# A change to a kernel

A Trainium2 kernel in raw Bass. Each change is traced through the code before it is run; then its result is given, and at the end why.

## The inputs

From the reference program:

~~~python
D_MODEL = 1024
BATCH = 1
SEQ = 256
DEPTH = 2
HEAD_DIM = 64
BLOCK = 128
A_Q_HEADS = 8
A_KV_HEADS = 2
A_WINDOW = 128
B_Q_HEADS = 8
B_KV_HEADS = 2
CMP_LEN = 32
CMP_STRIDE = 16
CMP_HIDDEN = 128
SLC_LEN = 64
N_SLC = 16
N_LOCAL_SLC = 2
B_WINDOW = 512
D_FF = 2816
CONV_WIDTH = 3
ROPE_THETA = 10000.0
EPS = 1e-6
TINY = 1e-30
A_WIDTH = A_Q_HEADS * HEAD_DIM
A_KV_WIDTH = A_KV_HEADS * HEAD_DIM
B_WIDTH = B_Q_HEADS * HEAD_DIM
B_KV_WIDTH = B_KV_HEADS * HEAD_DIM
N_NSA_GATES = 3 * B_Q_HEADS
IN_SIZES = (A_WIDTH, A_KV_WIDTH, A_KV_WIDTH,
            B_WIDTH, B_KV_WIDTH, B_KV_WIDTH, B_KV_WIDTH, B_KV_WIDTH, B_KV_WIDTH, B_KV_WIDTH,
            N_NSA_GATES, D_MODEL, D_MODEL)
IN_COLS = sum(IN_SIZES)
MIX_WIDTH = D_MODEL
ATTN_HEADS = 8
ATTN_HEAD_DIM = 64
ATTN_DIM = ATTN_HEADS * ATTN_HEAD_DIM
CONV_DIM = D_MODEL // 4
POOL_WINDOWS = (2, 4, 8, 16)
N_POOL_GROUPS = len(POOL_WINDOWS)
POOL_DIM = D_MODEL // 4
POOL_GD = POOL_DIM // N_POOL_GROUPS
Q_BLOCK = 128
def setup_inputs(seed=0):
    out = dict(first_inputs(seed))
    for name, value in second_inputs(seed + 1).items():
        if name != "x":
            out[name + "_2"] = value
    return out
def setup_inputs(seed=0):
    import zlib
    import numpy as np
    out = dict(_drawn_inputs(seed))
    spreads = {}
    factors = {'cmp_b1': 4.194, 'ffn_conv_b': 3.927, 'pool_scale_2': 4.378}
    for name, (base, spread) in spreads.items():
        noise = np.random.default_rng([zlib.crc32(name.encode()), seed]).standard_normal(out[name].shape)
        drawn = base * np.exp(spread * noise) if base else spread * noise
        out[name] = __import__('jax').numpy.asarray(drawn.astype(out[name].dtype))
    for name, factor in factors.items():
        out[name] = (out[name] * factor).astype(out[name].dtype)
    return out
~~~

## The kernel

This version passes the check below. Parts that the changes do not touch are left out, as marked.

~~~python
from contextlib import ExitStack
import numpy as np
import concourse.bass as bass
from concourse import mybir
F32 = mybir.dt.float32
F32R = mybir.dt.float32r
I32 = mybir.dt.int32
ALU = mybir.AluOpType
ACT = mybir.ActivationFunctionType
AX_X = mybir.AxisListType.X
ds = bass.ds
P = 128
S = 256
D = 1024
KD = D // P
DEPTH = 2
FF = 2816
KF = FF // P
HD = 64
# ... lines 20 to 22 left out
SCALE = HD ** -0.5
# ... lines 24 to 26 left out
RING, RAW = 4, 3
# ... lines 28 to 120 left out
PLAN = Plan()
PANELS = [0, 1, 2, 3, 4, 5, 9, 8, 7, 6]
# ... lines 123 to 131 left out
def build(nc, a, out):
# ... lines 133 to 143 left out
    hsA = sb("hsA", [P, KD, 2 * S], F32R)[0]
# ... lines 145 to 203 left out
    U2 = ws("U2", [P, 20, S])
    V2 = ws("V2", [P, 2, 512])
# ... lines 206 to 217 left out
    bank = [ctx.enter_context(nc.psum_tensor(f"bank{n}", [P, 512], F32)) for n in range(8)]
# ... lines 219 to 221 left out
    ident = C("ident")
    B1, PSC, CV2 = 0, 4, 8
    def sem(name):
        return ctx.enter_context(nc.semaphore(name))
# ... lines 226 to 232 left out
    sum_ready, low_ready, tile_out, pass_done = sem("sum_ready"), sem("low_ready"), sem("tile_out"), sem("pass_done")
# ... lines 234 to 241 left out
    vt_ready, vt_out = sem("vt_ready"), sem("vt_out")
# ... lines 243 to 252 left out
    stick_in = sem("stick_in")
# ... lines 254 to 260 left out
    def slot_free(eng, c):
        if c >= RING:
            kind, n = PLAN.free[c - RING]
            eng.wait_ge(sum_ready if kind == "sum" else pass_done, n)
# ... lines 265 to 303 left out
        return bank[EXTRA[t] if t in EXTRA else PLACED.get(t, t % 4)]
# ... lines 305 to 327 left out
    def _(sp):
# ... lines 329 to 354 left out
        def gate(L, j, c):
# ... lines 356 to 366 left out
        for L, p in enumerate(PLAN.one):
# ... lines 368 to 385 left out
            for kind, x, c, _ in p["branch"]:
                if kind == "gate":
                    gate(L, x, c)
                else:
                    d = raw[:, c % RAW, :].rearrange("p (b k n) -> p b k n", b=2, n=256)
                    load(c, [(d[:, b], a[nm][L, :, x * 256:x * 256 + 256].rearrange("(k p) n -> p k n", p=P))
                             for b, nm in enumerate(("w_branch_a", "w_branch_b"))])
            token_major(p["out"], a["w_out"][L])
            for j, (c, _) in enumerate(p["up"]):
# ... lines 395 to 398 left out
        for L, p in enumerate(PLAN.two):
            n = 2 * DEPTH + 3 * L
            def ffn(f, n_):
                for j, (c, _) in enumerate(p["up"][f]):
                    two(c, [a[nm][L, f, :, j * P:j * P + P] for nm in ("ffn_w_gate_2", "ffn_w_up_2")])
                    if j == 6:
                        gains(n_)
                token_major(p["down"][f], a["ffn_w_down_2"][L, f])
            ffn(0, n + 1)
            for s, (c, _) in enumerate(p["in"]):
                panel(c, a["w_in_2"][L], PANELS[s] * 256)
# ... lines 410 to 418 left out
    def _(act):
        seq = Seq(act, act_seq)
        cut, squares = [0], [0]
        def f(out_, in_, func, **kw):
            if func == ACT.Copy:
                return nc.scalar.activation(out_, in_, func, **kw)
            kw.setdefault("bias", 0.0)
            kw.setdefault("scale", 1.0)
            return nc.scalar.activation(out_, in_, func, **kw)
        def split_to(c, part=1):
            while cut[0] < min(2 * c + part + 1, 2 * PLAN.chunks):
                c_, part_ = cut[0] // 2, cut[0] % 2
                cut[0] += 1
                if part_ == 0:
                    act.wait_ge(landed[c_ % RAW], 32 * (c_ // RAW) + 32)
                    slot_free(act, c_)
                x, y = parts(c_)[part_]
                f(whi[c_ % RING][:, x:y], raw[:, c_ % RAW, x:y], ACT.Copy).then_inc(whi_ready, 1)
        def low_copy(t, n=S, scale=1.0):
            act.wait_ge(sum_ready, t + 1)
            if t in EXTRA:
                act.wait_ge(tile_out, t - 3)
            f(low[:, t % 4, 0:n], tile_bank(t)[:, n:2 * n], ACT.Copy, scale=scale).then_inc(low_ready, 1)
# ... lines 442 to 452 left out
        def rsqrt(n, th, which, factor):
# ... lines 454 to 456 left out
            seq.link(f(ns[:, th, k + 3:k + 4], ns[:, th, k + 1:k + 2], ACT.Ln, scale=factor / D, bias=ns[:, th, k + 2:k + 3]))
            f(ns[:, th, k + 3:k + 4], ns[:, th, k + 3:k + 4], ACT.Exp, scale=-0.5).then_inc(r_ready, 1)
        def norm(n, next_c):
            for th in range(2):
# ... lines 461 to 463 left out
                if th:
                    split_to(next_c + 1)
# ... lines 466 to 473 left out
                split_to(next_c)
                high(n, th)
                if th == 0:
                    split_to(next_c + 1, 0)
        def high(n, th):
            for dh in range(2):
                act.wait_ge(ht_ready, h_at(n, th, dh))
                hT = y_bank(th, dh)[:, :].rearrange("p (k t) -> p k t", t=P)
                f(hsA[:, 4 * dh:4 * dh + 4, th * P:th * P + P], hT, ACT.Copy).then_inc(hi_ready, 1)
        def token_major(n, tiles):
            stage = STAGES[n - 1]
            steps = len(stage["groups"])
            for i in range(steps - stage["skew"] + 1):
                split_to(stage["c"] + i + 3)
                if i == min(steps // 2, steps - stage["skew"]):
                    act.preload_act_table_set("natural_log_exp_and_others")
                    act.wait_ge(tile_out, tiles)
# ... lines 491 to 495 left out
        for th in range(2):
# ... lines 497 to 500 left out
            if th == 0:
                high(0, 0)
                split_to(0)
        split_to(1)
        high(0, 1)
        split_to(2)
        for t in range(2):
            low_copy(t)
        act.wait_ge(angles_ready, 1)
        f(sinT[:, :], ang[:, 3, :], ACT.Sin)
        f(cosT[:, :], ang[:, 3, :], ACT.Sin, scale=0.5).then_inc(tables_ready, 1)
        for L, p in enumerate(PLAN.one):
            n0, t0 = 2 * L, p["in"][0][1]
            in_cs = [c for c, _ in p["in"]] + [p[k][n][0] for n in range(2) for k in ("early", "cmp")]
            for c in range(12):
                early = L == 0 and c < 4
                if not early:
                    split_to(in_cs[c] + 3)
                if c in (7, 8):
                    n = c - 7
                    act.wait_ge(cmp_in, 2 * L + n + 1)
                    f(RH[:, n, :, 0:30], PB[:, n, 0:480].rearrange("p (k c) -> p k c", c=30), ACT.Copy).then_inc(cmp_hi, 1)
                if c in (9, 11):
                    low_copy(p["cmp"][c // 2 - 4][1], n=30)
                else:
                    t = p["early"][c // 2 - 4][1] if c > 7 else t0 + 2 * c
                    if t:
                        low_copy(t)
                        low_copy(t + 1)
                if early:
                    split_to(in_cs[c] + 3)
                if c == 3 and L == 0:
                    act.wait_ge(wg_in, 16 * DEPTH)
                    f(wgs[:, :, :, 0:24], wg[:, :, :, :], ACT.Copy).then_inc(wg_hi, 1)
                if c == 4:
                    act.wait_ge(gates_part, L + 1)
                    f(GS[:, :], bank[4][0:48, :], ACT.Copy).then_inc(gates_copied, 1)
                if c == 6:
                    act.wait_ge(gates_sum, L + 1)
                    f(gates[:, :, :], bank[4][:, 0:48].rearrange("p (b n) -> p b n", n=24), ACT.Sigmoid).then_inc(gates_ready, 1)
                if c == 4:
                    act.wait_ge(params_ready, 1)
                    for h in range(2):
                        ins = f(w2cur[:, h, :], w2all[:, L, 0, :], ACT.Copy)
                    ins.then_inc(cur_ready, 1)
                for n, (t, place) in enumerate(KEYS):
                    if t // 2 + 1 == c:
                        act.wait_ge(rope_done, 11 * L + ROPE.index(t) + 1)
                        f(KSW[HD:P, n, :], U1[0:HD, place, :], ACT.Copy)
                        f(KSW[0:HD, n, :], U1[HD:P, place, :], ACT.Copy).then_inc(kswap_done, 1)
                for n, t in enumerate(VALS):
                    if t // 2 + 1 == c:
                        act.wait_ge(vt_ready, 3 * L + n + 1)
                        f(V1[:, n, :, :], bank[5][:, 0:S].rearrange("p (b k) -> p b k", k=P), ACT.Copy).then_inc(vt_out, 1)
                if c in (9, 11):
                    n = c // 2 - 4
                    act.wait_ge(tile_out, p["cmp"][n][1] + 1)
# ... lines 558 to 560 left out
            low_copy(third)
            act.wait_ge(cmp_kv, L + 1)
            act.wait_ge(rope_done, 11 * L + len(ROPE))
            f(KC[:, :], bank[6][:, 0:30], ACT.Copy)
            f(VC[0:N_CMP, :, :], bank[6][0:N_CMP, P:2 * P].rearrange("p (g d) -> p g d", g=2), ACT.Copy).then_inc(cmp_kv_out, 1)
            split_to(p["early"][3][0] + 2)
            low_copy(third + 1)
            act.wait_ge(cmp_x, L + 1)
            f(PC[:, :, :, 0:N_CMP], PC[:, :, :, 0:N_CMP], ACT.Exp, scale=SCALE).then_inc(cmp_e, 1)
            done = len(MAPS) * L
            for i in range(len(MAPS) + SKEW + 3):
                if i in (1, 2):
                    low_copy(fourth + i - 1)
                if i in (2, 3):
                    for n in (2 * i - 4, 2 * i - 3):
                        act.wait_ge(cmp_t, 4 * L + n + 1)
                        f(PCT[0:N_CMP, n, :], bank[6 + n % 2][0:N_CMP, :], ACT.Copy).then_inc(cmp_t_out, 1)
                m = i - SKEW - 2
                if m == len(MAPS) - 1:
                    low_copy(p["fill"])
                if m in LAST_MAP:
# ... lines 582 to 584 left out
                    f(dst(0), src, ACT.Copy).then_inc(o_hi, 1)
                m = i - SKEW
                if m == len(MAPS) + 1:
                    low_copy(p["fill"] + 1)
                    split_to(p["early"][3][0] + 3)
                if 0 <= m < len(MAPS):
# ... lines 591 to 593 left out
                    f(PT[:, m % 2, :], bank[6 + m % 2][:, :], ACT.Copy).then_inc(pt_out, 1)
                if i < len(MAPS):
# ... lines 596 to 602 left out
                    for x in range(nh):
                        p_ = PB[:, i % RINGP, x * keys:(x + 1) * keys]
                        ins = f(p_, p_, ACT.Exp, bias=s_[:, 0, x:x + 1], scale=-1.0, accum_out=s_[:, 1, x:x + 1])
                    ins.then_inc(exp_ready, 1)
                if m == len(MAPS) - 1:
                    split_to(p["early"][3][0] + 3, 0)
# ... lines 609 to 611 left out
                    f(g_[:, n, :], g_[:, n, :], ACT.Sigmoid).then_inc(sg_ready, 1)
            for j in range(EARLY):
                if 0 < j < 3:
                    low_copy(p["fill"] + 1 + j)
                if j == 0:
                    act.wait_ge(tile_out, fourth + 2)
                sigmoids(j)
            def mixed_hi(x):
                for m in range(2):
                    j = 2 * x + m
# ... lines 622 to 632 stand in the diff
                    sigmoids(x)
                if n_ and p["branch"][n_ - 1][0] == "mix":
                    mixed_hi(p["branch"][n_ - 1][1])
            mixed_hi(3)
            nxt = token_major(n0 + 1, p["up"][0][1])
            norm(n0 + 1, nxt)
            act.preload_act_table_set("gelu_apprx_tanh_and_others")
            for j, (c, t) in enumerate(p["up"]):
                s = j % 2
                for n in range(2):
                    low_copy(t + n)
                    split_to(c + 3, n)
# ... lines 645 to 648 left out
                for n in range(2):
                    act.wait_ge(tile_out, t + n + 1)
# ... lines 651 to 653 left out
                    f(CB[:, s, n, :], UB[:, s, n, 2:S + 2], ACT.Identity,
                      scale=convT[:, 2, k:k + 1], bias=convT[:, 3, k:k + 1]).then_inc(c0_ready, 1)
            act.wait_ge(conv_ready, 44 * L + 2 * KF)
            f(CB[:, 1, 0, :], CB[:, 1, 0, :], ACT.Gelu_apprx_tanh).then_inc(act_ready, 1)
            nxt = token_major(n0 + 2, p["up"][-1][1] + 2)
            norm(n0 + 2, nxt)
        for L, p in enumerate(PLAN.two):
            n0 = 2 * DEPTH + 3 * L
            def ffn(k, n_):
                hid0 = KF * (DEPTH + 2 * L + k)
                act.preload_act_table_set("silu_and_others")
                for j, (c, t) in enumerate(p["up"][k]):
                    for n in range(2):
                        low_copy(t + n)
                    split_to(c + 3, 0)
                    act.wait_ge(tile_out, t + 1)
                    if j >= 2:
                        act.wait_ge(hid_ready, hid0 + j - 1)
                    f(CB[:, j % 2, 0, :], UB[:, j % 2, 0, 2:S + 2], ACT.Silu).then_inc(act_ready, 1)
                    split_to(c + 3, 1)
                nxt = token_major(n_, p["up"][k][-1][1] + 2)
                norm(n_, nxt)
            ffn(0, n0 + 1)
            if L == 0:
                f(identR[:, :], ident, ACT.Copy)
# ... lines 679 to 693 stand in the diff
                seq.link(f(s_, s_, ACT.Exp))
                f(s_, s_, ACT.Ln, bias=col[:, 1:2]).then_inc(ln_ready, 1)
            def sticks(h):
                act.wait_ge(cum_ready, 8 * L + h + 1)
                f(AB[:, h % 4, :], z_bank(h)[:, 0:384], ACT.Exp).then_inc(ab_ready, 1)
# ... lines 699 to 708 stand in the diff
            for h in (6, 7):
                sticks(h)
            for s in (2, 3):
                heads_hi(s)
            nxt = token_major(n0 + 2, p["up"][1][0][1])
            norm(n0 + 2, nxt)
            ffn(1, n0 + 3)
    @block.vector
    def _(dve):
        seq = Seq(dve, dve_seq)
        v = nc.vector
        cut = [0]
        def split_to(c, part=1):
            while cut[0] < min(2 * c + part + 1, 2 * PLAN.chunks):
                c_, part_ = cut[0] // 2, cut[0] % 2
                cut[0] += 1
                dve.wait_ge(whi_ready, cut[0])
                x, y = parts(c_)[part_]
                v.tensor_tensor(wlo[c_ % RING][:, x:y], raw[:, c_ % RAW, x:y], whi[c_ % RING][:, x:y].bitcast(F32), ALU.subtract)\
                    .then_inc(wlo_ready, 1)
        def tile_sum(t, dst, n=S, scale=1.0):
            b = t % 4
            dve.wait_ge(low_ready, t + 1)
            if scale == 1.0:
                v.tensor_tensor(dst, tile_bank(t)[:, 0:n], low[:, b, 0:n], ALU.add).then_inc(tile_out, 1)
            else:
                v.scalar_tensor_tensor(dst, tile_bank(t)[:, 0:n], scale, low[:, b, 0:n], ALU.mult, ALU.add).then_inc(tile_out, 1)
# ... lines 736 to 748 left out
        def norm(n, next_c):
            for th in range(2):
# ... lines 751 to 764 left out
                if th == 0:
                    split_to(next_c)
                lower(n, th)
            if n < LAST:
                split_to(next_c + 1)
        def scaled(n, th):
# ... lines 771 to 775 left out
            for dh in range(2):
                v.scalar_tensor_tensor(H[:, th, half(dh)], X[:, th, half(dh)], ns[:, th, 7:8],
                                       G2[:, half(dh)] if n else bank[6 + dh][:, :], ALU.mult, ALU.mult).then_inc(h_ready, 1)
        def lower(n, th):
            for dh in range(2):
                dve.wait_ge(hi_ready, h_at(n, th, dh))
                hi = hsA[:, 4 * dh:4 * dh + 4, th * P:th * P + P]
                v.tensor_tensor(hsA[:, 4 * dh:4 * dh + 4, S + th * P:S + th * P + P],
                                y_bank(th, dh)[:, :].rearrange("p (k t) -> p k t", t=P), hi.bitcast(F32), ALU.subtract)\
                    .then_inc(hs_ready, 1)
        def token_major(n):
            stage = STAGES[n - 1]
            steps = len(stage["groups"])
            for i in range(steps - stage["skew"] + 1):
                split_to(stage["c"] + i + 3)
# ... lines 791 to 814 left out
        split_to(0, 0)
        bias(0, 1, 1, 1.0)
        scaled(0, 1)
        split_to(0)
        turns()
        lower(0, 1)
        split_to(1)
        reduced(3)
        for t in range(2):
            tile_sum(t, U1[:, PLACE[t], :])
        split_to(2)
# ... lines 826 to 828 left out
        def parameters():
            dve.wait_ge(rows_t, 1)
            v.tensor_copy(vecT[:, :], bank[5][:, 0:20])
            for k in range(3):
                v.tensor_copy(convT[:, k, :], bank[5][:, (1 + k) * P:(1 + k) * P + 88])
            v.tensor_copy(convT[:, 3, :], bank[4][:, S:S + 88])
            seq.link(v.tensor_copy(posT[:, :], bank[4][:, S + P:S + 2 * P]))
# ... lines 836 to 838 left out
        for L, p in enumerate(PLAN.one):
            n0, t0 = 2 * L, p["in"][0][1]
            in_cs = [c for c, _ in p["in"]] + [p[k][n][0] for n in range(2) for k in ("early", "cmp")]
            def rope(r):
# ... lines 843 to 845 left out
                v.tensor_tensor(tm[:, r % 2, :], bank[6 + r % 2][:, 0:S], sinT[:, :], ALU.mult).then_inc(swap_used, 1)
# ... lines 847 to 849 left out
            def cmp_build(n):
                dve.wait_ge(tile_out, t0 + 10 + n + 1)
# ... lines 852 to 866 left out
            for c in range(12):
                early = L == 0 and c < 4
                if not early:
                    split_to(in_cs[c] + 3)
                if c in (7, 8):
                    cmp_lo(c - 7)
                if c < 8:
                    for t in (2 * c, 2 * c + 1):
                        if t0 + t >= 2:
                            tile_sum(t0 + t, U1[:, PLACE[t], :])
                elif c in (8, 10):
                    j = c // 2 - 4
                    for n in range(2):
                        tile_sum(p["early"][j][1] + n, gate_place(j)[:, n, :])
                else:
                    tile_sum(p["cmp"][c // 2 - 4][1], HC[:, c // 2 - 4, :], n=30)
# ... lines 883 to 888 left out
                for r, t in enumerate(ROPE):
                    if t // 2 + 1 == c:
                        rope(r)
                if early:
                    split_to(in_cs[c] + 3)
# ... lines 894 to 896 left out
            tile_sum(third, gate_place(2)[:, 0, :])
            split_to(p["early"][3][0] + 2)
            tile_sum(third + 1, gate_place(2)[:, 1, :])
            dve.wait_ge(gates_ready, L + 1)
            dve.wait_ge(cmp_z, L + 1)
            z = [bank[7 - 2 * par][:, 0:P].rearrange("p (b h c) -> p b h c", b=2, h=4) for par in range(2)]
# ... lines 903 to 914 left out
            gate = gates[:, :, :].rearrange("p b (h n) -> p (b h) n", n=3)
            def cmp_normalize():
# ... lines 917 to 920 left out
                seq.link(v.tensor_tensor(stc[:, 3, :], stc[:, 2, :], gate[:, :, 0], ALU.mult))
                v.tensor_tensor(rowsP, rowsP, per_row(3), ALU.mult).then_inc(cmp_p, 1)
            done = len(MAPS) * L
            for i in range(len(MAPS) + SKEW + 3):
                if i == 1:
                    cmp_normalize()
                if i in (2, 3):
                    tile_sum(fourth + i - 2, gate_place(3)[:, i - 2, :])
                if i < len(MAPS):
# ... lines 930 to 938 left out
                    for x in range(nh):
                        ins = v.tensor_tensor_reduce(PB[:, i % RINGP, x * keys:(x + 1) * keys], score_place(i, x, keys), m_, -SCALE,
# ... lines 941 to 959 left out
                if m == len(MAPS) - 1:
                    tile_sum(p["fill"], TA[:, 0, :])
                if m in LAST_MAP:
                    o = LAST_MAP.index(m)
                    dve.wait_ge(o_hi, 12 * L + o + 1)
                    dst, src = o_places(o)
                    v.tensor_tensor(dst(1), src, dst(0).bitcast(F32), ALU.subtract).then_inc(o_done, 1)
            def mixed_lo(x):
                for m in range(2):
                    j = 2 * x + m
# ... lines 970 to 976 stand in the diff
                        dve.wait_ge(mix_ready, 8 * L + x - 1)
                    for n in range(2):
                        tile_sum(t + n, gate_place(x)[:, n, :])
                    if n_ == 1:
                        split_to(c + 3)
                else:
                    if x:
                        dve.wait_ge(mix_ready, 8 * L + 2 * x)
# ... lines 985 to 992 stand in the diff
                    mixed_lo(p["branch"][n_ - 1][1])
            mixed_lo(3)
            nxt = token_major(n0 + 1)
            norm(n0 + 1, nxt)
            dve.wait_ge(ht_ready, h_at(n0 + 1, 1, 1))
            seq.link(v.memset(UB[:, :, :, 0:2], 0.0))
            def conv(j):
                y = CB[:, j % 2]
                for k in (1, 0):
                    for n in range(2):
# ... lines 1003 to 1014 left out
            for j, (c, t) in enumerate(p["up"]):
                if j:
                    conv(j - 1)
                for n in range(2):
                    if j >= 2:
                        dve.wait_ge(conv_ready, 44 * L + 2 * j - 2)
                    tile_sum(t + n, UB[:, j % 2, n, 2:S + 2])
                    split_to(c + 3, n)
            conv(KF - 1)
            nxt = token_major(n0 + 2)
            norm(n0 + 2, nxt)
        for L, p in enumerate(PLAN.two):
            n0 = 2 * DEPTH + 3 * L
            def ffn(k, n_):
                hid0 = KF * (DEPTH + 2 * L + k)
                for j, (c, t) in enumerate(p["up"][k]):
                    if j >= 2:
                        dve.wait_ge(hid_ready, hid0 + j - 1)
                    for n in range(2):
                        tile_sum(t + n, UB[:, j % 2, n, 2:S + 2])
                    split_to(c + 3)
# ... lines 1036 to 1045 stand in the diff
                    dve.wait_ge(cum_ready, 8 * L + h - 3)
                v.tensor_scalar(SP[:, h % 4, :], z_bank(h)[:, 0:384], Z_MAX, None, ALU.min).then_inc(min_ready, 1)
            def softplus(h):
                dve.wait_ge(ln_ready, 8 * L + h + 1)
                v.tensor_tensor(SP[:, h % 4, :], z_bank(h)[:, 0:384], SP[:, h % 4, :], ALU.max).then_inc(sp_ready, 1)
            def heads_lo(s):
                dve.wait_ge(stick_hi, 4 * L + s + 1)
                v.tensor_tensor(hsA[:, s, S:2 * S], bank[6 + s % 2][:, 0:S], hsA[:, s, 0:S].bitcast(F32), ALU.subtract)\
                    .then_inc(stick_done, 1)
            def pooled(n):
                dve.wait_ge(pool_sum, 2 * L + n + 1)
                k = PSC + 2 * L + n
# ... lines 1058 to 1070 stand in the diff
                if h == 5:
                    pooled(1)
                    heads_lo(0)
            for s in range(1, 4):
                heads_lo(s)
            nxt = token_major(n0 + 2)
            norm(n0 + 2, nxt)
            ffn(1, n0 + 3)
    @block.gpsimd
    def _(pool):
        seq = Seq(pool, pool_seq)
        g_ = nc.gpsimd
        def product(hid0, j, other, t=None):
# ... lines 1084 to 1086 left out
            if t is not None:
                pool.wait_ge(tile_out, t + 2)
# ... lines 1089 to 1100 left out
        for l in range(DEPTH):
# ... lines 1102 to 1105 left out
        for l in range(DEPTH):
            pin(wg[:, l, :, :], a["w_in"][l, :, GATE_COL:GA_COL].rearrange("(k p) n -> p k n", p=P), wg_in)
        pin(w2all[:, :, :, :], a["cmp_w2"].rearrange("l t p d -> p l t d"), params_in)
        for l in range(DEPTH):
# ... lines 1110 to 1116 left out
        for L, p in enumerate(PLAN.one):
            t0 = p["in"][0][1]
            for r, t in enumerate(ROPE):
                pool.wait_ge(tile_out, t0 + t + 1)
# ... lines 1121 to 1123 left out
            gate = gates[:, :, :].rearrange("p b (h n) -> p (b h) n", n=3)
            pool.wait_ge(gates_ready, L + 1)
            for m, (u, br) in enumerate(MAPS):
# ... lines 1127 to 1130 left out
                for x in range(nh):
                    p_ = PB[:, m % RINGP, x * keys:(x + 1) * keys]
                    at = 8 * qb + hs[0] + x
                    ins = g_.tensor_scalar(p_, p_, st[:, m % RINGP, 3, x:x + 1], gate[:, at:at + 1, br] if br else 1.0,
                                           ALU.mult, ALU.mult)
                ins.then_inc(probs_ready, 1)
            for j in range(KD):
# ... lines 1138 to 1140 left out
                pool.wait_ge(tile_out, p["mix_tile"][q] + mix_order(q).index((m, 1)) + 1)
# ... lines 1142 to 1149 left out
        for L, p in enumerate(PLAN.two):
            def ffn(k):
                for j, (_, t) in enumerate(p["up"][k]):
                    product(KF * (DEPTH + 2 * L + k), j, UB[:, j % 2, 1, 2:S + 2], t)
                pool.wait_ge(hid_ready, KF * (DEPTH + 2 * L + k + 1))
            ffn(0)
            pool.wait_ge(params_ready, 1)
            pool.wait_ge(tile_out, p["in"][6][1] + 2)
            seq.link(g_.memset(CU[:, :, 0:2], 0.0))
            seq.link(g_.memset(PS[:, :, 0:16], 0.0))
            for n in range(2):
                p_ = U2[:, 18 + n, :]
# ... lines 1162 to 1174 left out
            pool.wait_ge(tile_out, p["in"][8][1] + 2)
            for n in range(2):
                y, t = U2[:, 14 + n, :], U2[:, 16 + n, :]
# ... lines 1178 to 1186 left out
            pool.wait_ge(tile_out, p["in"][9][1] + 2)
            for n in range(2):
                x, y, dst = U2[:, 12 + n, :], U2[:, 14 + n, :], hsA[:, 4 + n, :]
                g_.tensor_tensor(U2[:, 16 + n, :], x, y, ALU.mult)
                seq.link(g_.tensor_tensor(dst[:, 0:S], x, y, ALU.mult))
                g_.tensor_tensor(dst[:, S:2 * S], U2[:, 16 + n, :], dst[:, 0:S].bitcast(F32), ALU.subtract).then_inc(sc_ready, 1)
# ... lines 1193 to 1195 left out
    def _(pe):
        mm = nc.tensor.matmul
        g32 = dict(skip_group_check=True)
        def chunk_here(c):
            pe.wait_ge(wlo_ready, 2 * c + 2)
        def tile(t, c, ks, beside=None, n=S):
            out_, slot = tile_bank(t), c % RING
            assert t not in EXTRA
            if t >= 4:
                pe.wait_ge(tile_out, t - 3)
            for x, (at, rhs) in enumerate(ks):
                def high():
                    return mm(out_[:, 0:2 * n], whi[slot][:, at:at + P], rhs[:, 0:2 * n], start=x == 0, stop=False, **g32)
                def lower():
                    return mm(out_[:, n:2 * n], wlo[slot][:, at:at + P], rhs[:, 0:n], start=False, stop=False, **g32)
                if x % 2:
                    lower()
                    ins = high()
                else:
                    high()
                    ins = lower()
                if x == len(ks) - 1:
                    ins.then_inc(sum_ready, 1)
                if beside is not None:
                    beside(x)
        def in_panel(m, k):
            return k * 256 + m * P
        def in_pair(m, k):
            return (m * KD + k) * P
        def two_tiles(ct, at):
            c, t = ct
            chunk_here(c)
            for m in range(2):
                tile(t + m, c, [(at(m, k), hsA[:, k, :]) for k in range(KD)])
        def transposes(n, th):
            for dh in range(2):
                pe.wait_ge(h_ready, h_at(n, th, dh))
                for x in range(4):
                    k = 4 * dh + x
                    ins = nc.tensor.transpose(y_bank(th, dh)[:, x * P:x * P + P], H[:, th, k * P:k * P + P], ident)
                ins.then_inc(ht_ready, 1)
        def enter(n, chunks, at):
            def both(k, th):
                return hsA[:, k, :].rearrange("p (x t) -> p x t", x=2)[:, :, th * P:th * P + P]
            for c, t in chunks:
                pe.wait_ge(whi_ready, 2 * c + 2)
                for dh in range(2):
                    pe.wait_ge(hs_ready, h_at(n, 0, dh))
                    for m in range(2):
                        if dh == 0 and t + m >= 4 and t + m not in EXTRA:
                            pe.wait_ge(tile_out, t + m - 3)
                        out_ = tile_bank(t + m)[:, :].rearrange("p (x t) -> p x t", x=2)[:, :, 0:P]
                        for k in range(4 * dh, 4 * dh + 4):
                            mm(out_, whi[c % RING][:, at(m, k):at(m, k) + P], both(k, 0), start=k == 0, stop=False, **g32)
                if n == 0 and t == 0:
                    transposes(0, 1)
            if n:
                transposes(n, 1)
            for j, (c, t) in enumerate(chunks):
                chunk_here(c)
                def upper(m, k):
                    out_ = tile_bank(t + m)[:, :].rearrange("p (x t) -> p x t", x=2)[:, :, P:2 * P]
                    return mm(out_, whi[c % RING][:, at(m, k):at(m, k) + P], both(k, 1), start=False, stop=j == 0 and k == KD - 1, **g32)
                def lower(m, k):
                    return mm(tile_bank(t + m)[:, S:2 * S], wlo[c % RING][:, at(m, k):at(m, k) + P], hsA[:, k, 0:S],
                              start=False, stop=j > 0 and k == KD - 1, **g32)
                for dh in range(2):
                    if j == 0:
                        pe.wait_ge(hi_ready, h_at(n, 1, dh))
                        for m in range(2):
                            for k in range(4 * dh, 4 * dh + 4):
                                lower(m, k)
                    pe.wait_ge(hs_ready, h_at(n, 1, dh))
                    for m in range(2):
                        for k in range(4 * dh, 4 * dh + 4):
                            ins = upper(m, k)
                            if j:
                                ins = lower(m, k)
                        if dh:
                            ins.then_inc(sum_ready, 1)
        def token_major(n, src, waits=None, insert=None, lead=None):
# ... lines 1277 to 1279 left out
            def products(i, th, ks=None):
# ... lines 1281 to 1283 left out
                for x, k in enumerate(mine):
# ... lines 1285 to 1293 left out
            for i in range(steps - skew):
                chunk_here(c0 + i)
# ... lines 1296 to 1301 left out
            for i in range(steps - skew, steps):
                chunk_here(c0 + i)
# ... lines 1304 to 1316 left out
        for dh in range(2):
            ins = mm(bank[6 + dh][:, :], ones[:, :], gain0[:, half(dh)], start=True, stop=True, **g32)
# ... lines 1319 to 1321 left out
        for L, p in enumerate(PLAN.one):
            n0, t0 = 2 * L, p["in"][0][1]
            def compress(n):
                c, t = p["cmp"][n]
                out_, slot = tile_bank(t), c % RING
                def product(m):
                    def of(x):
                        k = 8 * m + x
                        if k == 0:
                            chunk_here(c)
                            pe.wait_ge(tile_out, t - 3)
# ... lines 1333 to 1339 left out
            def early_tile(j, m, beside=None):
                c, t = p["early"][j]
                chunk_here(c)
                tile(t + m, c, [(in_pair(m, k), hsA[:, k, :]) for k in range(KD)], beside)
            first = 3 if THREE[n0] else 2
            for c in range(9):
                if c == 0:
                    enter(n0, p["in"][:first], in_panel)
                elif c == 8:
                    for m in range(2):
                        early_tile(0, m, compress(0)(m))
                elif c >= first:
                    two_tiles(p["in"][c], in_panel)
                if c == 4:
                    pe.wait_ge(wg_split, 1)
                    pe.wait_ge(params_ready, 1)
                    for k in range(KD):
                        ins = mm(bank[4][0:48, :], wgs[:, L, k, :], hsA[:, k, :], start=k == 0, stop=k == KD - 1, **g32)
                    ins.then_inc(gates_part, 1)
                if c == 5:
                    pe.wait_ge(gates_copied, L + 1)
                    for b in range(2):
                        g_ = bank[4][:, 24 * b:24 * b + 24]
# ... lines 1363 to 1367 left out
                if c == 2 and L == 0:
                    pe.wait_ge(rows_in, 16 * N_ROWS)
                    for r in range(6):
                        ins = nc.tensor.transpose(bank[5][:, r * P:r * P + P] if r < 4 else bank[4][:, (r - 2) * P:(r - 1) * P],
                                                  rows[:, r, :], ident)
                    ins.then_inc(rows_t, 1)
                for t in (2 * c - 2, 2 * c - 1):
                    if t in ROPE:
                        r = ROPE.index(t)
                        pe.wait_ge(tile_out, t0 + t + 1)
                        if r >= 2:
                            pe.wait_ge(swap_used, 11 * L + r - 1)
                        mm(bank[6 + r % 2][:, 0:S], C("swap"), U1[:, PLACE[t], :], start=True, stop=True, **g32)\
                            .then_inc(swap_ready, 1)
                    if t in VALS:
                        n = VALS.index(t)
                        pe.wait_ge(tile_out, t0 + t + 1)
                        if n:
                            pe.wait_ge(vt_out, 3 * L + n)
                        elif L == 0:
                            pe.wait_ge(params_ready, 1)
                        else:
                            pe.wait_ge(tile_out, t0 + 6)
                        for b in range(2):
                            ins = nc.tensor.transpose(bank[5][:, b * P:b * P + P], U1[:, PLACE[t], b * P:b * P + P], ident)
                        ins.then_inc(vt_ready, 1)
# ... lines 1394 to 1397 left out
            pe.wait_ge(vt_out, 3 * L + 3)
            pe.wait_ge(cur_ready, L + 1)
            pe.wait_ge(swap_used, 11 * L + len(ROPE))
            mm(bank[6][:, 0:30], w2cur[:, :, :].rearrange("p r d -> p (r d)"), HC[:, 0, :], start=True, stop=True, **g32)
            for g in range(2):
                ins = mm(bank[6][0:N_CMP, P + HD * g:P + HD * g + HD], HC[:, 1, N_CMP * g:N_CMP * g + N_CMP], w2all[:, L, 1, :],
# ... lines 1404 to 1408 left out
            for qb in range(2):
                for h in range(8):
                    r, at = HD * (h % 2), (4 * qb + h // 2) * 16
                    ins = mm(bank[7 - 2 * (h % 2)][:, at:at + N_CMP], U1[r:r + HD, QB + h // 2, qb * P:qb * P + P],
# ... lines 1413 to 1416 left out
            pe.wait_ge(tile_out, third + 2)
            done = len(MAPS) * L
            def mixed_tile(c, t, m, b):
                chunk_here(c)
                tile(t, c, [((4 * b + k) * 256 + m * P, hsB[:, 4 * b + k, :]) for k in range(4)])
            for i in range(len(MAPS) + SKEW + 1):
                if i < len(MAPS):
# ... lines 1424 to 1430 left out
                    for x, h in enumerate(hs):
# ... lines 1432 to 1438 left out
                if i in (2, 3):
                    pe.wait_ge(cmp_p, L + 1)
                    for n in (2 * i - 4, 2 * i - 3):
# ... lines 1442 to 1444 left out
                        for x in range(4):
                            ins = nc.tensor.transpose(bank[6 + n % 2][0:N_CMP, x * P:(x + 1) * P], PC[:, qb, 4 * g + x, 0:N_CMP], ident)
                        ins.then_inc(cmp_t, 1)
                m = i - SKEW
                if 0 <= m < len(MAPS):
# ... lines 1450 to 1456 left out
                    for kb in range(nk):
                        for x in range(nh):
                            ins = nc.tensor.transpose(bank[6 + m % 2][:, (kb * nh + x) * P:(kb * nh + x + 1) * P],
                                                      PB[:, m % RINGP, (x * nk + kb) * P:(x * nk + kb + 1) * P], ident)
                    ins.then_inc(pt_ready, 1)
                m = i - SKEW - 1
                if 0 <= m < len(MAPS):
# ... lines 1464 to 1469 left out
                    if m < 2:
                        pe.wait_ge(tile_out, fourth + 2)
# ... lines 1472 to 1475 left out
                    if br == 1:
                        x0 = (hs[0] - 4 * g) * P
                        for e in range(2):
                            mm(bank[2 + o % 2][HD * e:HD * e + HD, 0:n // 2], VC[0:N_CMP, g, :],
                               every_other(PCT[0:N_CMP, 2 * g + qb, x0:x0 + n], e), start=True, stop=False, **g32)
                    for kb in range(qb + 1):
                        for e in range(2):
                            ins = mm(bank[2 + o % 2][HD * e:HD * e + HD, 0:n // 2], V1[:, br, kb, HD * g:HD * g + HD],
# ... lines 1484 to 1493 left out
            for kind, x, c, t in p["branch"]:
                if kind == "gate":
                    two_tiles((c, t), in_pair)
                else:
                    for n, (m, b) in enumerate(mix_order(x)):
                        if x or b:
                            mixed_tile(c, t + n, m, b)
            token_major(n0 + 1, MS, lambda k: (mix_split, 8 * L + k + 1), 2)
            enter(n0 + 1, p["up"][:3], in_pair)
            for ct in p["up"][3:]:
                two_tiles(ct, in_pair)
            token_major(n0 + 2, hid, lambda k: (hid_ready, KF * L + k + 1), 2)
        for L, p in enumerate(PLAN.two):
            n0 = 2 * DEPTH + 3 * L
            def ffn(k, n_):
                enter(n_ - 1, p["up"][k][:3], in_pair)
                for ct in p["up"][k][3:]:
# ... lines 1511 to 1529 stand in the diff
            def logits(s):
                pair = [(z_bank(h), U2[HD * (h % 2):HD * (h % 2) + HD, s, :], U2[HD * (h % 2):HD * (h % 2) + HD, 4 + s, :])
                        for h in (2 * s, 2 * s + 1)]
                if s == 1:
                    pe.wait_ge(tile_out, p["in"][8][1] + 2)
                if s == 2:
                    pe.wait_ge(tile_out, p["in"][9][1] + 2)
                if s == 3:
                    pe.wait_ge(ab_ready, done + 3)
                for b_, q_, k_ in pair:
                    mm(b_[:, 0:S], k_[:, 0:P], q_, start=True, stop=False, **g32)
                for b_, q_, k_ in pair:
                    mm(b_[:, S:S + P], k_[:, P:S], q_[:, P:S], start=False, stop=False, **g32)
                for b_, _, _ in pair:
                    mm(b_[:, :].rearrange("p (x t) -> p x t", x=2)[:, :, 0:P], identR[:, :], stickR[:, :, :],
                       start=False, stop=False, **g32).then_inc(z_ready, 1)
            def sums(h):
                b_, s_ = z_bank(h), SP[:, h % 4, :]
                pe.wait_ge(sp_ready, done + h + 1)
                mm(b_[:, 0:S + P], C("ntri"), s_, start=False, stop=False, **g32)
                mm(b_[:, P:S], nones[:, :], s_[:, S:S + P], start=False, stop=True, **g32).then_inc(cum_ready, 1)
            def values(s):
                b_ = bank[6 + s % 2]
                pe.wait_ge(ab_ready, done + 2 * s + 2)
                if s == 1:
                    pe.wait_ge(side_done, 2 * L + 2)
                if s >= 2:
                    pe.wait_ge(stick_done, 4 * L + s - 1)
                for e in range(2):
                    h = 2 * s + e
                    mm(b_[HD * e:HD * e + HD, 0:S], V2[:, 0, h * HD:h * HD + HD], AB[:, h % 4, 0:S], start=True, stop=False, **g32)
                for e in range(2):
                    h = 2 * s + e
# ... lines 1563 to 1577 stand in the diff
            sums(5)
            values(1)
            sums(6)
            def last_heads(out_products):
                out_products([4, 5])
                sums(7)
                values(2)
                out_products([6, 7])
                values(3)
                pe.wait_ge(stick_done, 4 * L + 3)
            def ready(k):
                return (stick_done, 4 * L + k + 1) if k < 4 else (sc_ready, 2 * L + k - 3) if k < 6 else (side_done, 2 * L + k - 5)
            token_major(n0 + 2, hsA, ready, 2, last_heads)
            ffn(1, n0 + 3)
# ... lines 1592 to 1598 left out
def kernel(**inputs):
# ... lines 1600 to 1604 left out
    handles = {n: nc.dram_tensor(f"in_{n}", v.shape, mybir.dt.from_np(v.dtype), kind="ExternalInput").ap()
               for n, v in arrays.items()}
    out = nc.dram_tensor("result", (1, S, D), F32, kind="ExternalOutput").ap()
# ... lines 1608 to 1610 left out
~~~

## The check

Each version is built for the chip and then run in the instruction-level simulator with its race detector on. The run must end, and the outputs must be finite and agree with the reference within bounds. A version can fail by a data race, a semaphore race, a deadlock, NaN or inf, wrong values, a read of memory that it has not written, or a refusal by the build. The simulator fills memory that was never written with NaN and refuses most reads of bytes that still belong to an earlier tile.

## Change 1, to the kernel above

~~~diff
--- before.py
+++ after.py
@@ -622,11 +622,13 @@
                     act.wait_ge(mix_ready, 8 * L + j + 1)
                     f(MS[:, j, 0:S], MX[:, m, :], ACT.Copy).then_inc(mix_hi, 1)
             for n_, (kind, x, c, t) in enumerate(p["branch"]):
-                if n_ != 1:
+                if kind == "gate" and n_ != 1:
                     split_to(c + 3)
                 for n in range(2 if kind == "gate" else 4 if n_ else 0):
                     low_copy(t + n)
-                if n_ == 1:
+                    if kind == "mix" and n == 1:
+                        split_to(c + 3)
+                if n_ < 2:
                     split_to(c + 3)
                 if kind == "gate":
                     act.wait_ge(tile_out, t + 2)
@@ -679,15 +681,6 @@
                 for x in range(2):
                     ins = f(stickR[:, x, :], C("stick"), ACT.Copy)
                 ins.then_inc(stick_in, 1)
-            for n, (c, t) in enumerate(p["in"]):
-                split_to(c + 3)
-                for k in range(2):
-                    low_copy(t + k, scale=SCALE if n < 2 else 1.0)
-                for q in range(4):
-                    if (8 + q) // 2 + 1 == n:
-                        act.wait_ge(vt_ready, 3 * DEPTH + 4 * L + q + 1)
-                        f(V2[:, :, q * P:(q + 1) * P], bank[6 + q % 2][:, 0:S].rearrange("p (b k) -> p b k", k=P), ACT.Copy)\
-                            .then_inc(vt_out, 1)
             def logs(h):
                 s_ = SP[:, h % 4, :]
                 act.wait_ge(min_ready, 8 * L + h + 1)
@@ -699,10 +692,24 @@
             def heads_hi(s):
                 act.wait_ge(stick_pv, 4 * L + s + 1)
                 f(hsA[:, s, 0:S], bank[6 + s % 2][:, 0:S], ACT.Copy).then_inc(stick_hi, 1)
-            for h in range(0, 8):
+            for n, (c, t) in enumerate(p["in"]):
+                if n < 9:
+                    split_to(c + 3)
+                for k in range(2):
+                    if n == 9:
+                        logs(2 * k)
+                    low_copy(t + k, scale=SCALE if n < 2 else 1.0)
+                    if n == 9 and k == 0:
+                        logs(1)
+                        sticks(0)
+                for q in range(4):
+                    if (8 + q) // 2 + 1 == n:
+                        act.wait_ge(vt_ready, 3 * DEPTH + 4 * L + q + 1)
+                        f(V2[:, :, q * P:(q + 1) * P], bank[6 + q % 2][:, 0:S].rearrange("p (b k) -> p b k", k=P), ACT.Copy)\
+                            .then_inc(vt_out, 1)
+            for h in range(3, 8):
                 logs(h)
-                if h >= 2:
-                    sticks(h - 2)
+                sticks(h - 2)
                 if h == 5:
                     heads_hi(0)
             heads_hi(1)
@@ -970,7 +977,7 @@
                     dve.wait_ge(mix_hi, 8 * L + j + 1)
                     v.tensor_tensor(MS[:, j, S:2 * S], MX[:, m, :], MS[:, j, 0:S].bitcast(F32), ALU.subtract).then_inc(mix_split, 1)
             for n_, (kind, x, c, t) in enumerate(p["branch"]):
-                if n_ > 1:
+                if kind == "gate" and n_ > 1:
                     split_to(c + 3)
                 if kind == "gate":
                     if x >= EARLY + 2:
@@ -985,8 +992,8 @@
                     for n, (m, b) in enumerate(mix_order(x)):
                         if x or n:
                             tile_sum(t + n, TA[:, 2 * m + b, :])
-                        if x == 0 and n == 1:
-                            split_to(c + 2)
+                        if n == 1:
+                            split_to(c + 3 if x else c + 2)
                     if x == 0:
                         split_to(c + 3)
                 if n_ and p["branch"][n_ - 1][0] == "mix":
@@ -1036,10 +1043,6 @@
                 nxt = token_major(n_)
                 norm(n_, nxt)
             ffn(0, n0 + 1)
-            for n, (c, t) in enumerate(p["in"]):
-                split_to(c + 3)
-                for k in range(2):
-                    tile_sum(t + k, U2[:, 2 * PANELS[n] + k, :], scale=SCALE if n < 2 else 1.0)
             def clamped(h):
                 dve.wait_ge(z_ready, 8 * L + h + 1)
                 if h >= 4:
@@ -1058,13 +1061,25 @@
                 seq.link(v.tensor_scalar(hsA[:, 6 + n, 0:S], pooled_place(n), vecT[:, k:k + 1], 1.0, ALU.mult, ALU.mult))
                 v.scalar_tensor_tensor(hsA[:, 6 + n, S:2 * S], pooled_place(n), vecT[:, k:k + 1],
                                        hsA[:, 6 + n, 0:S].bitcast(F32), ALU.mult, ALU.subtract).then_inc(side_done, 1)
-            for h in range(3):
-                clamped(h)
-            for h in range(8):
+            for n, (c, t) in enumerate(p["in"]):
+                if n < 9:
+                    split_to(c + 3)
+                for k in range(2):
+                    if n == 9 and k == 0:
+                        clamped(0)
+                        clamped(1)
+                    if n == 9 and k == 1:
+                        softplus(0)
+                        clamped(2)
+                        clamped(3)
+                        softplus(1)
+                        softplus(2)
+                    tile_sum(t + k, U2[:, 2 * PANELS[n] + k, :], scale=SCALE if n < 2 else 1.0)
+            for h in range(3, 8):
                 softplus(h)
-                if h + 3 < 6:
-                    clamped(h + 3)
                 if h == 3:
+                    clamped(4)
+                    clamped(5)
                     pooled(0)
                 if h in (4, 5):
                     clamped(h + 2)
@@ -1511,19 +1526,6 @@
                     two_tiles(ct, in_pair)
                 token_major(n_, hid, lambda k_: (hid_ready, KF * (DEPTH + 2 * L + k) + k_ + 1), 2)
             ffn(0, n0 + 1)
-            for n, ct in enumerate(p["in"]):
-                if n == 0:
-                    enter(n0 + 1, p["in"][:3], in_panel)
-                elif n > 2:
-                    two_tiles(ct, in_panel)
-                for q in range(4):
-                    if (8 + q) // 2 + 1 == n:
-                        pe.wait_ge(tile_out, p["in"][0][1] + 8 + q + 1)
-                        if q >= 2:
-                            pe.wait_ge(vt_out, 3 * DEPTH + 4 * L + q - 1)
-                        for b in range(2):
-                            ins = nc.tensor.transpose(bank[6 + q % 2][:, b * P:b * P + P], U2[:, 8 + q, b * P:b * P + P], ident)
-                        ins.then_inc(vt_ready, 1)
             done = 8 * L
             if L == 0:
                 pe.wait_ge(stick_in, 1)
@@ -1563,15 +1565,35 @@
                     ins = mm(b_[HD * e:HD * e + HD, P:S], V2[:, 1, h * HD:h * HD + HD], AB[:, h % 4, S:S + P],
                              start=False, stop=True, **g32)
                 ins.then_inc(stick_pv, 1)
-            logits(0)
-            logits(1)
+            for n, ct in enumerate(p["in"]):
+                if n == 0:
+                    enter(n0 + 1, p["in"][:3], in_panel)
+                elif n == 9:
+                    c, t = ct
+                    logits(0)
+                    chunk_here(c)
+                    tile(t, c, [(in_panel(0, k), hsA[:, k, :]) for k in range(KD)])
+                    logits(1)
+                    sums(0)
+                    tile(t + 1, c, [(in_panel(1, k), hsA[:, k, :]) for k in range(KD)])
+                    sums(1)
+                elif n > 2:
+                    two_tiles(ct, in_panel)
+                for q in range(4):
+                    if (8 + q) // 2 + 1 == n:
+                        pe.wait_ge(tile_out, p["in"][0][1] + 8 + q + 1)
+                        if q >= 2:
+                            pe.wait_ge(vt_out, 3 * DEPTH + 4 * L + q - 1)
+                        for b in range(2):
+                            ins = nc.tensor.transpose(bank[6 + q % 2][:, b * P:b * P + P], U2[:, 8 + q, b * P:b * P + P], ident)
+                        ins.then_inc(vt_ready, 1)
             pe.wait_ge(vt_out, 3 * DEPTH + 4 * L + 4)
             for n in range(2):
                 pe.wait_ge(pool_in, 2 * L + n + 1)
                 mm(pooled_place(n), poolw[:, L, n, :], U2[:, 18 + n, :], start=True, stop=True, **g32).then_inc(pool_sum, 1)
             logits(2)
-            for h in range(4):
-                sums(h)
+            sums(2)
+            sums(3)
             values(0)
             logits(3)
             sums(4)
~~~

### Trace

1. Hunks in the diff's order.
 - ACT, branch loop: moves `split_to(c + 3)` among the `low_copy` calls (whi, raw, `whi_ready`).
 - ACT, second phase: removes the `p["in"]` loop before `logs`. It returns after `heads_hi` with `n < 9` on the split, and with `logs(0..2)` and `sticks(0)` inside panel 9. The tail loop starts at h=3.
 - DVE, branch loop (two hunks): the split for a mix moves after tile n==1 (wlo, `wlo_ready`).
 - DVE, second phase: removes the `p["in"]` loop and re-adds it with `clamped(0..3)` and `softplus(0..2)` in panel 9 (SP, `min_ready`, `sp_ready`, `tile_out`).
 - PE, second phase: removes the `p["in"]` loop (enter, two_tiles, V transposes) from just after `ffn(0, n0 + 1)`. It returns after the function definitions, with logits(0), logits(1), sums(0) and sums(1) inside panel 9 (z banks, `z_ready`, `cum_ready`). `logits(2)`, `sums(2)` and `sums(3)` follow.

2. ACT branch loop. For n_=0 the `low_copy` range is 0, so a split before or after it gives the same stream. For n_=1 the split stays last; if that entry is a mix, the extra call at n==1 only advances `cut` sooner and the later call is empty. For a later mix, `split_to(c + 3)` now follows two low copies. Can PE starve? Tiles of chunk c need `chunk_here(c)`, that is `wlo_ready` 2c+2, and chunks up to c+2 were split in earlier entries. `slot_free` for c+3 looks at chunk c-1, whose products precede those of c on PE's queue. No new cycle.

3. DVE branch loop. A mix with x>0 now sums tiles n=0 and n=1, then calls `split_to(c + 3)`. That waits `whi_ready`, which ACT raises after its `low_copy(t+1)`; the DVE's `tile_sum(t+1)` needs the same low copy and comes first. The two orders agree, so this closes.

4. Panel 9 across three engines, with t = `p["in"][9][1]`, L=0.
 - PE: logits(0), tile t, logits(1), sums(0), tile t+1, sums(1).
 - DVE: clamped(0), clamped(1), sum t, softplus(0), clamped(2), clamped(3), softplus(1), softplus(2), sum t+1.
 - ACT: logs(0), low t, logs(1), sticks(0), logs(2), low t+1.

 Does a cycle arise? clamped(0) and clamped(1) wait `z_ready` 1 and 2, which logits(0) gives. logs(0) waits `min_ready` 1. low t waits `sum_ready` t+1 from tile t, which is issued after logits(0). softplus(0) waits `ln_ready` 1. sums(0) waits `sp_ready` 1. clamped(2) and clamped(3) wait `z_ready` 3 and 4 from logits(1), which precedes sums(0) on PE. logs(1) waits `min_ready` 2; sticks(0) waits `cum_ready` 1 from sums(0); logs(2) waits `min_ready` 3. softplus(2) waits `ln_ready` 3. Tile t+1 then reaches low t+1 and the sum. Every wait points to something earlier, so this part is acyclic.

5. Operands of the early logits. logits(0) reads U2[0] and U2[4], which are panels 0 and 2, tiles t0 and t0+4. PE has already waited `tile_out` >= t0+12 for the V transpose q=3 at n=6, so both are written. logits(1) waits `tile_out` >= `p["in"][8][1] + 2`, which DVE reaches before panel 9. Its U2[1] and U2[5] are older. Which banks `z_bank` names is among the left-out lines; the wait on panel 8 for s=1 and on panel 9 for s=2 still precedes the uses.

6. DVE and ACT tails. DVE: softplus(3), clamped(4), clamped(5), pooled(0), softplus(4), clamped(6) and so on. clamped(4) waits `cum_ready` 1 by `8 * L + h - 3`, already given by sums(0). logits(2) supplies `z_ready` 5 and 6 after `tile_out` t+2. sums(3) needs softplus(3), which precedes clamped(4), and softplus(3) needs logs(3), the first item of ACT's tail. `AB[:, h % 4]` keeps its order. This closes.

7. Waits around the removed PE loop. What now stands between `ffn(0, n0 + 1)` and `enter(n0 + 1, ...)`? The hunk leaves `done = 8 * L`, `if L == 0:`, `pe.wait_ge(stick_in, 1)`, then only definitions, then the loop. Formerly the wait came after the panels; now it comes before `enter`. Who raises `stick_in`? ACT's `ins.then_inc(stick_in, 1)` after the copies into stickR, under `if L == 0`, placed after ACT's own `ffn(0, n0 + 1)`. That function ends with `norm(n_, nxt)`, n_ = n0+1 = 2*2+1 = 5.

8. Does ACT get through `norm(5, ...)` without PE's `enter`? In the loop `for th in range(2)` it calls `high(n, th)`, with `act.wait_ge(ht_ready, h_at(n, th, dh))`. For th=1 that needs `ht_ready` from `transposes(5, 1)`. On PE this call is in `enter`: `if n:` / `transposes(n, 1)`, after the first pass over the chunks. Its increments are `ins.then_inc(ht_ready, 1)`, once per dh.

9. Could another line supply it? The unprinted part of PE's `token_major` presumably transposes half 0, since `enter` waits for `hs_ready` of th=0 and nothing printed transposes it for n>0. If it also did half 1, `enter` would transpose and count that half twice. `stick_in` has only the one printed increment. The `high` call sits at loop level, unconditional on th. So for L=0: PE waits for `stick_in` 1; ACT, which the Trainium skill's PSUM page describes as a strict FIFO queue, waits in `high(5, 1)` for `ht_ready`; its producer stands behind PE's wait. DVE's `lower(5, 1)` waits `hi_ready` behind the same point. The semaphore wait is never met.

10. Weighing. The branch moves, the panel 9 interleaving and the tails close on their counts. The moved loop leaves `pe.wait_ge(stick_in, 1)` ahead of the `enter` that ACT needs before it can raise `stick_in`. This holds on every schedule, at the first layer of the second program, before any altered arithmetic there runs. The expected end is a hang, with PE at `stick_in` and ACT at `ht_ready`.

Verdict before the run: it deadlocks (chance of passing: 4 in 100).

### Result

The version deadlocked.

~~~text
DeadlockException: Deadlock detected!
simulate(): machine quiescent with 34 timeline(s) still parked — deadlock:
  core 0 I-15947: parked on SemWait { wait: SyncWait { sync_type: semaphore, id: 187, ant_name: Some("stick_in"), wait_mode: sem_ge_imm, wait_value: Some(1), wait_reg: None }, receive_overhead_ns: 12 }
  core 0 I-3287: parked on SemWait { wait: SyncWait { sync_type: semaphore, id: 135, ant_name: Some("ht_ready"), wait_mode: sem_ge_imm, wait_value: Some(23), wait_reg: None }, receive_overhead_ns: 8 }
  core 0 I-624: parked on SemWait { wait: SyncWait { sync_type: semaphore, id: 104, ant_name: Some("wlo_ready"), wait_mode: sem_ge_imm, wait_value: Some(314), wait_reg: None }, receive_overhead_ns: 0 }
  core 0 I-7152: parked on SemWait { wait: SyncWait { sync_type: semaphore, id: 136, ant_name: Some("hi_ready"), wait_mode: sem_ge_imm, wait_value: Some(23), wait_reg: None }, receive_overhead_ns: 7 }
[cut]
~~~

## Trying a fix

Steps 7 to 9 found it: PE is parked on `stick_in` 1, ACT on `ht_ready` 23 and DVE on `hi_ready` 23. One repair is to let `enter` run first yet guard `identR` and `stickR`; the wait then belongs directly before `logits(0)`, their first reader.

~~~diff
--- before.py
+++ after.py
@@ -1528,6 +1528,4 @@
             ffn(0, n0 + 1)
             done = 8 * L
-            if L == 0:
-                pe.wait_ge(stick_in, 1)
             def logits(s):
                 pair = [(z_bank(h), U2[HD * (h % 2):HD * (h % 2) + HD, s, :], U2[HD * (h % 2):HD * (h % 2) + HD, 4 + s, :])
@@ -1571,4 +1569,6 @@
                 elif n == 9:
                     c, t = ct
+                    if L == 0:
+                        pe.wait_ge(stick_in, 1)
                     logits(0)
                     chunk_here(c)
~~~

PE now issues `enter`, so ACT can finish its norm, write `identR` and `stickR`, and raise `stick_in` before panel 9 needs it. No count changes, and the panel 9 waits follow one order on all three engines. The remaining risk is what the hang hid: the earlier uses of `SP`, `AB` and the `z_bank` banks rest partly on left-out placements. The printed bank waits in `logits` still fit, so a pass is likely. Chance of passing: 86 in 100.

The patched version passed the check.

The run confirms that `enter` now runs ahead of the wait and that nothing the hang hid fails the check; the patched version was not run on a chip. The patch cures the fault and keeps the branch moves and the panel 9 interleaving. The wait also holds back the four products of `logits(0)` that read only `U2`; directly before the product with `identR` and `stickR` would be a later place. The `z_bank` placements stay left out.

## Why change 1 failed

The rule is the code's: each engine follows its own program order, so a wait must not stand ahead of work that the raising engine needs first. Before the change the whole panel loop, and so `enter`, came ahead of the `stick_in` wait.

A chip would hang too: the Trainium skill's page on debugging hangs names unsatisfiable waits as a cause (not run).

The trace in hindsight. The verdict before the run was right. Steps 7 and 8 decided it, and they hold.

Step 2's "For n_=0 the `low_copy` range is 0" rests on entry 0 of `p["branch"]` being a mix, which the left-out lines of `PLAN` settle.

Step 9 guessed that the unprinted part of PE's `token_major` transposes half 0, which the results do not contradict. Step 5 left the `z_bank` banks open. The patched version keeps the panel 9 interleaving and the branch moves and passes, so those doubts close for the simulator.

To carry over. When a loop is moved past a one-time wait that stayed behind, list what the waiting engine now issues only after that wait, and check whether the engine that raises the semaphore needs any of it first.
